# A change to a kernel

A Trainium2 kernel in Tile for eight cores. Each change is traced through the code before it is run; then its result is given, and at the end why.

## The inputs

From the reference program:

~~~python
D_MODEL = 1024
BATCH = 1
SEQ = 1024
DEPTH = 1
N_META = 16
BLOCK_Q = 128
EPS = 1e-6
NEG_INF = -1e30
SSM_WIDTH = D_MODEL // 2
SSM_GROUP = 16
SSM_GROUPS = SSM_WIDTH // SSM_GROUP
SSM_STATE = 64
DT_MIN = 1e-3
DT_MAX = 1e-1
ATT_HEADS = 4
QK_DIM = 64
V_DIM = 2 * QK_DIM
ATT_WIDTH = ATT_HEADS * V_DIM
QK_COLS = ATT_HEADS * 2 * QK_DIM
IN_COLS = SSM_WIDTH + 2 * QK_COLS + ATT_WIDTH + 2 * D_MODEL
SPLITS = (SSM_WIDTH,
          SSM_WIDTH + QK_COLS,
          SSM_WIDTH + 2 * QK_COLS,
          SSM_WIDTH + 2 * QK_COLS + ATT_WIDTH,
          SSM_WIDTH + 2 * QK_COLS + ATT_WIDTH + D_MODEL)
D_FF = ((8 * D_MODEL // 3 + 127) // 128) * 128
CONV_W = 3
kernel_name = 'hybrid_s5_diffattn_convffn_block'
~~~

The reference program's inputs, by name, type and shape, before any split over the cores:

~~~text
x: bfloat16 [1, 1024, 1024]
meta_tokens: bfloat16 [16, 1024]
norm1_g: bfloat16 [1, 1024]
w_in: bfloat16 [1, 1024, 4096]
ssm_a_re: bfloat16 [1, 32, 64]
ssm_a_im: bfloat16 [1, 32, 64]
ssm_log_dt: bfloat16 [1, 32]
ssm_b_re: bfloat16 [1, 32, 64, 16]
ssm_b_im: bfloat16 [1, 32, 64, 16]
ssm_c_re: bfloat16 [1, 32, 16, 64]
ssm_c_im: bfloat16 [1, 32, 16, 64]
ssm_d: bfloat16 [1, 32, 16]
ssm_glu_w: bfloat16 [1, 512, 512]
ssm_glu_b: bfloat16 [1, 512]
q_norm_g: bfloat16 [1, 64]
k_norm_g: bfloat16 [1, 64]
lam_q1: bfloat16 [1, 64]
lam_k1: bfloat16 [1, 64]
lam_q2: bfloat16 [1, 64]
lam_k2: bfloat16 [1, 64]
subln_g: bfloat16 [1, 128]
w_ssm_out: bfloat16 [1, 512, 1024]
w_att_out: bfloat16 [1, 512, 1024]
w_o: bfloat16 [1, 1024, 1024]
norm2_g: bfloat16 [1, 1024]
w_up: bfloat16 [1, 1024, 5632]
conv_w: bfloat16 [1, 3, 2816]
conv_b: bfloat16 [1, 2816]
w_down: bfloat16 [1, 2816, 1024]
~~~

## The kernel

This version passes the check below. Parts that the changes do not touch are left out, as marked.

~~~python
import math
from contextlib import ExitStack
import concourse.bass as bass
from concourse import mybir
BF = mybir.dt.bfloat16
F32 = mybir.dt.float32
HF = mybir.dt.float16
AF = mybir.ActivationFunctionType
ALU = mybir.AluOpType
AX = mybir.AxisListType
ALL = ("core_a", "core_b", "hbm")
GROUPS = [list(range(8))]
EPS = 1e-6
# ... lines 14 to 26 left out
def bc(ap, axis, n):
    a = ap.unsqueeze(axis)
    shape = list(a.shape)
    shape[axis] = n
    return a.broadcast_to(shape)
def kernel(tc, ins, outs):
    nc = tc.nc
    ET = mybir.EngineType
    region = ExitStack()
    region.enter_context(tc.manual_schedule(engines={ET.Activation, ET.SP, ET.Pool, ET.DVE, ET.PE}))
    out = outs[0]
    V, S, G, T = nc.vector, nc.scalar, nc.gpsimd, nc.tensor
    sy = nc.sync
    ds = bass.ds
    SET_EXP = "natural_log_exp_and_others"
    SET_GELU = "gelu_apprx_tanh_and_others"
    x = ins["x"][0]
    meta = ins["meta_tokens"]
    w_in = ins["w_in"][0]
    st = ExitStack()
    const = st.enter_context(tc.tile_pool(name="const", bufs=1))
    wp = st.enter_context(tc.tile_pool(name="wp", bufs=1))
    early = ExitStack()
    e1 = early.enter_context(tc.tile_pool(name="early1", bufs=1))
    mid = ExitStack()
    ep = mid.enter_context(tc.tile_pool(name="mid", bufs=1, side="right"))
    ek = mid.enter_context(tc.tile_pool(name="midk", bufs=2, side="right"))
    ident = const.tile([128, 128], BF, name="ident")
    identh = const.tile([128, 128], HF, name="identh")
    ones_bf = const.tile([128, 128], BF, name="ones_bf")
    pA = const.tile([128, 8], F32, name="pA")
    pB = const.tile([128, 8], F32, name="pB")
    pD = const.tile([128, 10], F32, name="pD")
# ... lines 60 to 65 stand in the diff
    xown_m = const.tile([64, 2, 1024], BF, name="xown_m")
    xown_h = const.tile([2, 1024], BF, name="xown_h")
    hown = const.tile([128, 8, 2, 65], HF, name="hown")
    sigs = const.tile([128, 8, 130], HF, name="sigs")
    siga = const.tile([128, 8, 130], HF, name="siga")
    ysend = const.tile([128, 8, 2, 65], BF, name="ysend")
    yrecv = const.tile([128, 8, 2, 65], BF, name="yrecv")
    asend8 = const.tile([128, 8, 65], BF, name="asend8")
    arecv = const.tile([128, 8, 65], BF, name="arecv")
    KB = 1024
    rec = wp.tile([128, 8, 1024], HF, name="rec", offset=20 * KB)
# ... lines 77 to 81 left out
    wst = e1.tile([128, 8, 384], BF, name="wst")
    wqkvh = e1.tile([128, 8, 448], HF, name="wqkvh")
# ... lines 84 to 89 left out
    hnT = e1.tile([128, 8, 1040], HF, name="hnT")
    wu = e1.tile([128, 8, 64], BF, name="wu")
    w_g = e1.tile([128, 8, 2048], BF, name="w_g")
    Wt = e1.tile([128, 4, 28, 16], BF, name="Wt")
    TB = e1.tile([128, 4, 2, 8, 16], BF, name="TB")
    pa = e1.tile([128, 28, 16], F32, name="pa")
    pb = e1.tile([128, 28, 16], F32, name="pb")
    pag = [e1.tile([128, 8, 16], F32, name="pag%d" % i) for i in range(2)]
# ... lines 98 to 101 left out
    prD = ep.tile([10, 128], BF, name="prD")
# ... lines 103 to 106 left out
    crow = ep.tile([64, 2, 2, 64], BF, name="crow")
    S.dma_start(out=prA[:], in_=ins["norm1_g"][0].rearrange("(m p) -> m p", p=128))
    pid = nc.partition_id()
    par = pid % 2
    opar = 1 - par
# ... lines 112 to 115 left out
    G.affine_select(out=ident[:], in_=ident[:], compare_op=ALU.not_equal, fill=1.0, base=0,
                    pattern=[[-1, 128]], channel_multiplier=1)
# ... lines 118 to 148 left out
    wk = w_in.rearrange("(k p) n -> p k n", p=128)
    sy.dma_start(out=xb[:], in_=xv[ds(pid // 4, 1), ds(pid % 4, 1)].rearrange("a b n d -> (a b n) d"))
    for t in range(3):
        sy.dma_start(out=wst[:, :, 128 * t:128 * t + 128], in_=wk[:, :, ds(512 + 512 * t + head * 128, 128)])
    for o in range(2):
        sy.dma_start(out=xm[8 * o:8 * o + 8, :], in_=mv[ds(par if o == 0 else opar, 1)][0])
    sy.dma_start(out=wu[:], in_=wk[:, :, ds(pid * 64, 64)])
    for h2 in range(2):
        sy.dma_start(out=bre[64 * h2:64 * h2 + 64], in_=ins["ssm_b_re"][0].rearrange("g s c -> s g c"))
        sy.dma_start(out=bim[64 * h2:64 * h2 + 64], in_=ins["ssm_b_im"][0].rearrange("g s c -> s g c"))
    sy.dma_start(out=crow[:, 0], in_=bc(ins["ssm_c_re"][0].rearrange("g c s -> (g c) s"), 1, 2))
    sy.dma_start(out=crow[:, 1], in_=bc(ins["ssm_c_im"][0].rearrange("g c s -> (g c) s"), 1, 2))
    sy.dma_start(out=prC[0:66, :], in_=ins["conv_w"][0].rearrange("j (m p) -> (j m) p", p=128))
    sy.dma_start(out=prC[66:88, :], in_=ins["conv_b"][0].rearrange("(m p) -> m p", p=128))
    sy.dma_start(out=prC[88:96, :], in_=ins["norm2_g"][0].rearrange("(m p) -> m p", p=128))
    sy.dma_start(out=prC[96:100, :], in_=ins["ssm_glu_b"][0].rearrange("(m p) -> m p", p=128))
    sy.dma_start(out=prC[100:101, :], in_=ins["subln_g"][:, :])
    xs = x.rearrange("(s two) d -> two s d", two=2)
    for a in range(2):
        sy.dma_start(out=xown_m[:, a, :], in_=xs[a, ds(pid * 64, 64)])
    sy.dma_start(out=hal_d[0, :, :], in_=meta[14:16, :])
# ... lines 170 to 175 stand in the diff
    V.tensor_copy(identh[:], ident[:])
    c01 = ep.tile([128, 2], F32, name="c01")
    V.memset(c01[:, 0:1], 0.0)
    V.memset(c01[:, 1:2], 1.0)
    V.tensor_copy(pf[:], c01[:, ds(par, 1)])
    opf = ep.tile([128, 1], F32, name="opf")
    V.tensor_scalar(opf[:], pf[:], -1.0, 1.0, op0=ALU.mult, op1=ALU.add)
# ... lines 183 to 186 left out
    V.tensor_copy(sl[:], slp[:, ds(head, 1)])
# ... lines 188 to 191 left out
    V.tensor_scalar(posB[:, 0:4], bc(nn[:, 0], 1, 4), pf[:], None, op0=ALU.add)
    V.tensor_scalar(posB[:, 4:8], bc(nn[:, 0], 1, 4), opf[:], None, op0=ALU.add)
    V.tensor_scalar(ind[:], nn[:], 15.0, None, op0=ALU.is_gt)
    V.tensor_scalar(tmp1[:], pf[:], -2.0, -15.0, op0=ALU.mult, op1=ALU.add)
# ... lines 196 to 199 left out
    masks = ep.tile([128, 2, 128], BF, name="masks")
# ... lines 201 to 212 left out
    pp = ps1.enter_context(tc.psum_pool(name="pp1", bufs=2))
    def ptile(pool, shape, dt, tag, bufs=None):
        return pool.tile(shape, dt, name=tag, tag=tag, **({"bufs": bufs} if bufs else {}))
    n1g = pA[:]
    n2g = pC[:, 88:96]
    glub = pC[:, 96:100]
    are = pB[:, 0:4]
    aim = pB[:, 4:8]
    dcol = pD[:, 0:4]
    kT = ep.tile([68, 2, 1040], HF, name="kT")
    qT = ep.tile([68, 2, 520], HF, name="qT")
    vt = ep.tile([128, 9, 192], BF, name="vt")
    hmeta = ep.tile([128, 8, 16], HF, name="hmeta")
    NP = lambda b: 16 if b == 8 else 128
    col0 = lambda b: (b // 4) * 520 + 8 + 128 * (b % 4)
    state = {}
    def norm(src, P, i):
        ss = ek.tile([128, 1], F32, name="ss")
        rr = ek.tile([128, 1], F32, name="rr")
        S.activation(sqj[:P, :], src[:P, :], AF.Square, accum_out=ss[:P, :])
        S.activation(rr[:P, :], ss[:P, :], AF.Ln, scale=1.0 / 1024, bias=epst[:P, :])
# ... lines 234 to 240 stand in the diff
    def fetch(b):
        R = (par if b < 4 else opar) * 4 + b % 4
        src = rec[:, ds(R, 1), :].rearrange("p a (k t) -> p (a k) t", k=8)
        return V.tensor_copy(hnT[:, :, col0(b):col0(b) + 128], src)
    def project(b):
# ... lines 246 to 252 stand in the diff
        state[b] = (P, n0, own, qps)
    def qk_norm(bs):
        P = NP(bs[0])
        nz = 4 if len(bs) == 1 else 6
        sq2 = scr[:, 0:384].rearrange("p (a d) -> p a d", a=6)
        s4 = ek.tile([128, 6], F32, name="s4")
        spans = []
        for b, o in zip(bs, (0, 4)):
            _, n0, own, qps = state[b]
            n = 4 - n0
            qv = qps[:, 0:256].rearrange("p (a d) -> p a d", a=4)
            spans.append((b, n0, o, n, qps, qv))
            S.activation(sq2[:P, o:o + n], qv[:P, n0:4], AF.Square)
        V.tensor_reduce(s4[:P, 0:nz], sq2[:P, 0:nz], axis=AX.X, op=ALU.add)
        for b, n0, o, n, qps, qv in spans:
            S.copy(vt[:P, b, :], qps[:P, 256:448])
        S.activation(s4[:P, 0:nz], s4[:P, 0:nz], AF.Ln, scale=1.0 / 64, bias=epst[:P, :])
        S.activation(s4[:P, 0:nz], s4[:P, 0:nz], AF.Exp, scale=-0.5)
        for b, n0, o, n, qps, qv in spans:
            V.tensor_tensor(qk_ext[:P, b, n0:4, 0:64], qv[:P, n0:4], bc(s4[:P, o:o + n], 2, 64), op=ALU.mult)
        tq = ptile(pp, [68, 6, 128], HF, "tq", 2)
        for b, n0, o, n, qps, qv in spans:
# ... lines 275 to 278 left out
    def qk_out(bs):
# ... lines 280 to 284 left out
        else:
            c0 = col0(bs[0])
            V.tensor_scalar(qT[:, :, c0:c0 + 128], tq[:, 0:2, :], gqk[:], None, op0=ALU.mult)
            V.tensor_copy(kvo[:, :, :, c0:c0 + 128], tq[:, 2:6, :].rearrange("p (o j) s -> p o j s", o=2))
    tp = norm(xb, 128, 0)
# ... lines 290 to 303 left out
    G.tensor_tensor(wqkvh[:, :, 384:448], wu[:], bc(n1g, 2, 64), op=ALU.mult)
# ... lines 305 to 311 left out
    Sel = ep.tile([128, 4, 224], BF, name="Sel")
    G.memset(Sel[:], 0.0)
    for m in range(4):
        G.tensor_copy(Sel[:, m, 96:128], ident[:, m:128:4])
    G.tensor_copy(E_sw[:], IJ[:, ds(par, 1), :].squeeze(1))
    def outer2(dst, e0, a0, e1_, a1, n, sub, e, A, B):
# ... lines 318 to 323 stand in the diff
    dt_ = ep.tile([128, 4], F32, name="dt_")
    adt = ep.tile([128, 4], F32, name="adt")
    th = ep.tile([128, 4], F32, name="th")
    rnd = ep.tile([128, 4], F32, name="rnd")
    th8 = ep.tile([128, 4], F32, name="th8")
    mag = ep.tile([128, 4, 44], F32, name="mag")
# ... lines 330 to 332 left out
    rot = ep.tile([128, 2, 4, 130], F32, name="rot", tag="rot")
    rotC, rotS = rot[:, 0], rot[:, 1]
    scr3 = scr[:].rearrange("p (g e) -> p g e", g=4)
    def fold(k):
        if k in (2, 5):
            S.activation(wqkvh[:, k, 0:384], wst[:, k, :], AF.Copy, scale=n1g[:, k:k + 1])
        else:
            V.tensor_scalar(wqkvh[:, k, 0:384], wst[:, k, :], n1g[:, k:k + 1], None, op0=ALU.mult)
    S.activation(dt_[:], ldt[:], AF.Exp)
# ... lines 342 to 355 left out
    for g in range(2):
        V.tensor_scalar(Pt[:, g, :], EX[:], th[:, g:g + 1], ph0[:], op0=ALU.mult, op1=ALU.add)
    V.tensor_scalar(rnd[:], th8[:], MAGIC, MAGIC, op0=ALU.add, op1=ALU.subtract)
    for g in range(2, 4):
        V.tensor_scalar(Pt[:, g, :], EX[:], th[:, g:g + 1], ph0[:], op0=ALU.mult, op1=ALU.add)
    V.tensor_tensor(th8[:], th8[:], rnd[:], op=ALU.subtract)
    V.tensor_scalar(sc44, Pt[:], MAGIC, MAGIC, op0=ALU.add, op1=ALU.subtract)
# ... lines 363 to 366 left out
    tp = norm(xm, 16, 1)
    for g in range(4):
        V.tensor_scalar(rotS[:, g, :], nvec[:], th8[:, g:g + 1], None, op0=ALU.mult)
    V.tensor_scalar(scr3, rotS, MAGIC, MAGIC, op0=ALU.add, op1=ALU.subtract)
    V.tensor_copy(hmeta[:], tp[:, :, 0:16])
    V.tensor_tensor(rotS, rotS, scr3, op=ALU.subtract)
    V.tensor_copy(hnT[:].rearrange("p k (o s) -> p k o s", o=2)[:, :, :, 0:8],
                  tp[:, :, 0:16].rearrange("p k (o s) -> p k o s", o=2))
    V.scalar_tensor_tensor(rotC, in0=rotS, scalar=-1.0, in1=rotS, op0=ALU.mult, op1=ALU.max)
# ... lines 376 to 411 stand in the diff
    G.tensor_scalar(lbr[64:128, :], Qt[64:128, :, 36], -1.0, None, op0=ALU.add)
    G.tensor_scalar(lbi[0:64, :], Qt[0:64, :, 36], -1.0, None, op0=ALU.mult)
    G.tensor_copy(lbi[64:128, :], Pt[64:128, :, 36])
    G.tensor_tensor(f_r[:], lbr[:], are, op=ALU.mult)
    G.tensor_tensor(t4[:], lbi[:], aim, op=ALU.mult)
    G.tensor_tensor(f_r[:], f_r[:], t4[:], op=ALU.add)
    G.tensor_tensor(f_r[:], f_r[:], den[:], op=ALU.mult)
    G.tensor_tensor(f_i[:], lbi[:], are, op=ALU.mult)
    G.tensor_tensor(t4[:], lbr[:], aim, op=ALU.mult)
    G.tensor_tensor(f_i[:], f_i[:], t4[:], op=ALU.subtract)
    G.tensor_tensor(f_i[:], f_i[:], den[:], op=ALU.mult)
    G.tensor_tensor(bbr[:], bre[:], bc(f_r[:], 2, 16), op=ALU.mult)
    G.tensor_tensor(t64[:], bim[:], bc(f_i[:], 2, 16), op=ALU.mult)
    G.tensor_tensor(bbr[:], bbr[:], t64[:], op=ALU.subtract)
    G.tensor_tensor(bbi[:], bim[:], bc(f_r[:], 2, 16), op=ALU.mult)
    G.tensor_tensor(t64[:], bre[:], bc(f_i[:], 2, 16), op=ALU.mult)
    G.tensor_tensor(bbi[:], bbi[:], t64[:], op=ALU.add)
    G.tensor_scalar(crs[:], c_r[:], sgn[:], None, op0=ALU.mult)
    G.tensor_scalar(cis[:], c_i[:], sgn[:], None, op0=ALU.mult)
    G.tensor_copy(CC[0:64], c_r[0:64])
    G.tensor_scalar(CC[64:128], c_i[64:128], -1.0, None, op0=ALU.mult)
    G.tensor_tensor(Pm[:], Pt[:, :, 0:28], bc(dmask[:], 1, 4), op=ALU.mult)
    G.tensor_tensor(Qm[:], Qt[:, :, 0:28], bc(dmask[:], 1, 4), op=ALU.mult)
    for g in range(4):
        PB, QB = Pt[:, g, 28:36], Qt[:, g, 28:36]
        outer2(TB[:, g, 0], PB, bbr[:, g], QB, bbi[:, g], 8, False, G, *pag)
        outer2(TB[:, g, 1], PB, bbi[:, g], QB, bbr[:, g], 8, True, G, *pag)
    for g in range(4):
# ... lines 440 to 450 stand in the diff
    qk_norm((1, 5))
    project(2)
    project(6)
    qk_out((0, 4))
    fetch(3)
    fetch(7)
    qk_norm((2, 6))
    project(3)
    project(7)
    qk_out((1, 5))
    lamp = ep.tile([64, 2], F32, name="lamp")
    V.tensor_tensor(lamp[:], pD[0:64, 6:10:2], pD[0:64, 7:10:2], op=ALU.mult)
    ones_f = ep.tile([64, 128], F32, name="ones_f")
    V.memset(ones_f[:], 1.0)
    lps = ptile(pp, [128, 2], F32, "w", 1)
    T.matmul(lps[:], lhsT=ones_f[:], rhs=lamp[:], start=True, stop=True)
    lame = ep.tile([128, 2], F32, name="lame")
    S.activation(lame[:], lps[:], AF.Exp)
    V.tensor_tensor(nlam[:], lame[:, 1:2], lame[:, 0:1], op=ALU.subtract)
    V.tensor_scalar(nlam[:], nlam[:], -(0.8 - 0.6), None, op0=ALU.add)
    tpc_ = ptile(pp, [128, 102], BF, "w", 1)
    T.transpose(tpc_[:, 0:101], prC[:], ident[0:101, 0:101])
# ... lines 473 to 480 stand in the diff
        if t == 0:
            tc.add_manual_dep(d.ins, first.ins.name,
                              mybir.DependencyInfo(mybir.DependencyClass.Sync, mybir.DependencyReason.DATA),
                              reason="loads behind the gather")
    sy.dma_start(out=w_glu[:], in_=ins["ssm_glu_w"][0].rearrange("(k p) n -> p k n", p=128))
    sy.dma_start(out=w_so[:], in_=ins["w_ssm_out"][0].rearrange("(k p) n -> p k n", p=128))
    sy.dma_start(out=w_ao[:], in_=ins["w_att_out"][0].rearrange("(k p) n -> p k n", p=128))
# ... lines 488 to 513 stand in the diff
        u_m = ep.tile([2, 4, 8, 16], BF, name="u_m")
        ups = w_([128, 8, 64], F32)
        for o in range(2):
            for m in range(4):
                for i in range(4):
                    T.matmul(ups[:, m * 2 + o, :], lhsT=Sel[:, m, 96 - 32 * i:224 - 32 * i],
                             rhs=vt[:, 4 * o + i, 128:192], start=(i == 0), stop=(i == 3))
        S.copy(u_sb[:].rearrange("p g t c -> p t g c"), ups[:].rearrange("p t (g c) -> p t g c", g=4))
        upm = w_([2, 8, 64], F32)
        for o in range(2):
            for m in range(4):
# ... lines 525 to 530 stand in the diff
            T.transpose(tu[:, g, 2:130], u_sb[:, g].rearrange("p t c -> p (t c)"), ident[:])
        V.tensor_copy(U[:], tu[:, :, 0:130])
    BT = ep.tile([128, 4, 2, 128], BF, name="BT")
    Mt = ep.tile([128, 4, 128], BF, name="Mt")
    zt = ep.tile([128, 4, 130], F32, name="zt")
    zs = ep.tile([128, 4, 130], F32, name="zs", tag="zy")
    Rt = ep.tile([128, 4, 130], F32, name="Rt")
    V1 = ep.tile([128, 4, 131], BF, name="V1")
    V2 = ep.tile([128, 4, 131], BF, name="V2")
    def ssm2():
        tpb = w_([128, 8, 128], BF)
        for g in range(4):
            for z in range(2):
                T.transpose(tpb[:, 2 * g + z, :], TB[:, g, z].rearrange("p a b -> p (a b)"), ident[:])
        S.copy(BT[:].rearrange("p g z s -> p (g z) s"), tpb[:])
        for gg in range(2):
            xp = w_([128, 2, 130], F32)
            xw = w_([128, 2, 130], F32)
            for g2 in range(2):
                g = 2 * gg + g2
                T.matmul(xp[:, g2, :], lhsT=BT[:, g, 0, :], rhs=U[:, g, :], start=True, stop=True)
                T.matmul(xw[:, g2, :], lhsT=BT[:, g, 1, :], rhs=U[:, g, :], start=True, stop=True)
# ... lines 553 to 559 stand in the diff
            for a in range(2):
                for m in range(4):
# ... lines 562 to 611 stand in the diff
    def att_meta():
        msf = ptile(p2, [128, 5, 2, 16], F32, "g", 1)
        for i in range(-1, 4):
            M = 8 if i < 0 else 128
            q0 = 0 if i < 0 else 8 + 128 * i
            for j in range(2):
                T.matmul(msf[:M, i + 1, j, :], lhsT=qT[:, j, q0:q0 + M], rhs=kv[:, j, :, 0:8], start=True, stop=(i >= 0))
                if i < 0:
                    T.matmul(msf[:M, 0, j, :], lhsT=ident[:M, :M], rhs=masks[:M, :, 0:8], start=False, stop=True)
        V.tensor_copy(msS[0:8, 0], msf[0:8, 0])
# ... lines 622 to 694 stand in the diff
        T.transpose(to[:, :M], on[:M, :], ident[:M, :M])
        if i < 0:
            V.tensor_scalar(asend8[:, 0, 0:1], to[:, 7:8], sub02[:], None, op0=ALU.mult)
        else:
            V.tensor_scalar(asend8[:, 2 * i:2 * i + 2, 1:65], to[:].rearrange("p (r s) -> p r s", r=2), sub02[:], None,
                            op0=ALU.mult)
# ... lines 701 to 729 stand in the diff
    late = ExitStack()
    lp = late.enter_context(tc.tile_pool(name="late", bufs=1, reuse_waits="tile"))
    lr = late.enter_context(tc.tile_pool(name="lateR", bufs=1, side="right", reuse_waits="tile"))
    ps4 = ExitStack()
    p4 = ps4.enter_context(tc.psum_pool(name="pp4", bufs=5, reuse_waits="tile"))
    p4d = ps4.enter_context(tc.psum_pool(name="pp4d", bufs=3, reuse_waits="tile"))
    w_up = []
    for c in range(11):
        t = lp.tile([128, 8, 2, 256], BF, name="w_up%d" % c, offset=8 * KB * c)
        for z in range(2):
            sy.dma_start(out=t[:, :, z, :], in_=wup[:, :, z, 256 * c:256 * c + 256])
        w_up.append(t)
    wdv = ins["w_down"][0].rearrange("(k p) n -> p k n", p=128)
    w_dn = []
    for c in range(2):
        t = lr.tile([128, 22, 512], BF, name="w_dn%d" % c)
        sy.dma_start(out=t[:], in_=wdv[:, :, 512 * c:512 * c + 512])
        w_dn.append(t)
# ... lines 748 to 755 left out
    r2 = lp.tile([128, 130], F32, name="r2", offset=B0 + 12000)
    hb = lp.tile([128, 4], F32, name="hb", offset=B0 + 12544)
    fin = lp.tile([128, 1024], BF, name="fin", offset=B0 + 12576)
    lk = lambda shape, dt, name, off, sz: [lp.tile(shape, dt, name="%s%d" % (name, i), offset=B0 + off + sz * i)
                                           for i in range(3)]
    am_ = lk([128, 3, 130], BF, "am", 12576, 800)
    sgt_ = lk([128, 130], BF, "sgt", 15040, 288)
# ... lines 763 to 769 stand in the diff
        V.tensor_scalar(dst[:], dst[:], 0.5, 0.5, op0=ALU.mult, op1=ALU.add)
    yv = yrecv[:].rearrange("p (t z) a s -> p t z (a s)", z=2)
    V.tensor_tensor(y512[:], yv[:, :, 0, :], yv[:, :, 1, :], op=ALU.add)
    for m in range(4):
        zp = ptile(p4, [128, 130], F32, "a")
        for k in range(4):
            T.matmul(zp[:], lhsT=w_glu[:, k, 128 * m:128 * m + 128], rhs=y512[:, k, :], start=(k == 0), stop=(k == 3))
        sgt = sgt_[m % 2]
# ... lines 778 to 784 stand in the diff
        for m in range(a, b):
            for k in range(4):
                T.matmul(so[:, m - a, :], lhsT=w_so[:, k, 128 * m:128 * m + 128], rhs=y2[:, k, :], start=(k == 0), stop=(k == 3))
        V.tensor_tensor(mix[:, a:b, :], so[:, 0:n, :], sigs[:, a:b, :], op=ALU.mult)
    for t, (a, b) in enumerate(trip):
        n = b - a
        ao = ptile(p4, [128, 3, 130], F32, "a")
# ... lines 792 to 796 left out
        V.tensor_tensor(am[:, 0:n, :], ao[:, 0:n, :], siga[:, a:b, :], op=ALU.mult)
        V.tensor_tensor(mix[:, a:b, :], mix[:, a:b, :], am[:, 0:n, :], op=ALU.add)
    for (a, b) in trip:
        n = b - a
        op_ = ptile(p4, [128, 3, 130], F32, "a")
        for m in range(a, b):
            o2 = op_[:, m - a, :].rearrange("p (a s) -> p a s", a=2)
            f = slice(128 * m, 128 * m + 128)
            for k in range(8):
                T.matmul(op_[:, m - a, :], lhsT=w_o[:, k, f], rhs=mix[:, k, :], start=(k == 0), stop=False)
            for z in range(2):
                T.matmul(o2[:, z, 1:65], lhsT=xown_m[:, z, f], rhs=ident[0:64, 0:64], start=False, stop=False)
            T.matmul(o2[:, :, 0], lhsT=xown_h[:, f], rhs=ident[0:2, 0:2], start=False, stop=True)
        V.tensor_copy(h2T[:, a:b, :].rearrange("p m (s a) -> p m a s", a=2),
                      op_[:, 0:n, :].rearrange("p m (a s) -> p m a s", a=2))
        S.activation(h2s[:, a:b, :], h2T[:, a:b, :], AF.Square)
# ... lines 813 to 821 stand in the diff
    ups = {}
    def ffn_up(m):
        wt = w_up[m // 2]
        c0 = (m % 2) * 128
        ap_ = ptile(p4, [128, 2, 130], F32, "a")
        for z in range(2):
            for k in range(8):
                T.matmul(ap_[:, z, :], lhsT=wt[:, k, z, c0:c0 + 128], rhs=h2g[:, k, :], start=(k == 0), stop=(k == 7))
        cv = cv_[m % 3]
        S.activation(cv[:], ap_[:, 0, 2:130], AF.Identity, scale=cw(2, m), bias=pC[:, 66 + m:67 + m])
        V.scalar_tensor_tensor(cv[:], in0=ap_[:, 0, 1:129], scalar=cw(1, m), in1=cv[:], op0=ALU.mult, op1=ALU.add)
        V.scalar_tensor_tensor(cv[:], in0=ap_[:, 0, 0:128], scalar=cw(0, m), in1=cv[:], op0=ALU.mult, op1=ALU.add)
        ups[m] = (ap_, cv)
    def ffn_act(m):
        ap_, cv = ups[m]
        gl = gl_[m % 3]
        S.activation(gl[:], cv[:], AF.Gelu_apprx_tanh)
# ... lines 839 to 845 left out
    for c, (c0, n) in enumerate(((0, 512), (512, 256), (768, 256))):
        dp = ptile(p4d, [128, 512], F32, "d")
        for m in range(n // 128):
            f = c0 // 128 + m
            T.matmul(dp[:, 128 * m:128 * m + 128], lhsT=h2T[:, f, 2:130], rhs=ident[:], start=(m == 0), stop=False,
                     skip_group_check=True)
# ... lines 852 to 856 left out
        with tc.collective(replica_groups=GROUPS, shared_outs=[ev], sems=1, stream="out%d" % c) as cc:
            (sem,) = cc.sems
            inc = cc.remote_dma_broadcast_einops(ev, fin[:, c0:c0 + n], remote_sem=sem, repeat="R p f -> S p R f")
            cc.wait_inc(sem, inc, acquire=[ev])
        sy.dma_start(out=ov[:, :, c0:c0 + n], in_=ev)
# ... lines 862 to 865 left out
~~~

## The check

Each version is built for the chip and then run in the instruction-level simulator with its race detector on. The run must end, and the outputs must be finite and agree with the reference within bounds. A version can fail by a data race, a semaphore race, a deadlock, NaN or inf, wrong values, a read of memory that it has not written, or a refusal by the build. The simulator fills memory that was never written with NaN and refuses most reads of bytes that still belong to an earlier tile. Tile gives a tile its slot at its first write; tiles of one tag take their slots in the order in which the code first writes them, while other ready work may be reordered; a deadlock over slots is found when the kernel is built.

## Change 1, to the kernel above

~~~diff
--- before.py
+++ after.py
@@ -60,6 +60,7 @@
     pC = const.tile([128, 101], F32, name="pC")
     pf = const.tile([128, 1], F32, name="pf")
     epst = const.tile([128, 1], F32, name="epst")
+    mhalf = const.tile([128, 1], F32, name="mhalf")
     sub02 = const.tile([128, 1], F32, name="sub02")
     gqk = const.tile([68, 1], F32, name="gqk")
     nlam = const.tile([128, 1], F32, name="nlam")
@@ -170,6 +171,7 @@
     sy.dma_start(out=hal_d[1:8, :, :], in_=x[0:896, :].rearrange("(r t) d -> r t d", t=128)[:, 126:128, :])
     wup = ins["w_up"][0].rearrange("(k p) (z n) -> p k z n", p=128, z=2)
     V.memset(epst[:], EPS)
+    V.memset(mhalf[:], -0.5)
     hpi = ep.tile([128, 1], F32, name="hpi")
     V.memset(hpi[:], TWO_PI / 4)
     V.memset(ones_bf[:], 1.0)
@@ -234,7 +236,7 @@
         S.activation(rr[:P, :], rr[:P, :], AF.Exp, scale=-0.5)
         xn = xns[i]
         V.tensor_scalar(xn[:P, :], src[:P, :], rr[:P, :], None, op0=ALU.mult)
-        tp = ptile(pp, [128, 8, 128], HF, "tp", 1)
+        tp = ptile(pp, [128, 8, 128], HF, "mm", 5)
         for k in range(8):
             T.transpose(tp[:, k, :P], xn[:P, 128 * k:128 * k + 128], identh[:P, :P])
         return tp
@@ -246,7 +248,7 @@
         P = NP(b)
         own = b < 4 or b == 8
         f0, n0 = (0, 0) if own else (128, 2)
-        qps = ptile(pp, [128, 448], F32, "mm", 4)
+        qps = ptile(pp, [128, 448], F32, "mm", 5)
         for k in range(8):
             l = hmeta[:, k, :] if b == 8 else hnT[:, k, col0(b):col0(b) + 128]
             T.matmul(qps[:P, f0:448], lhsT=l, rhs=wqkvh[:, k, f0:448], start=(k == 0), stop=(k == 7))
@@ -318,6 +320,17 @@
         e.tensor_tensor(A[:, 0:n, :], bc(e0, 2, 16), bc(a0, 1, n), op=ALU.mult)
         e.tensor_tensor(B[:, 0:n, :], bc(e1_, 2, 16), bc(a1, 1, n), op=ALU.mult)
         e.tensor_tensor(dst, A[:, 0:n, :], B[:, 0:n, :], op=ALU.subtract if sub else ALU.add)
+    small = lambda n: ep.tile([128, 4], F32, name=n)
+    lbr, lbi, den, f_r, f_i, t4 = [small(n) for n in ("lbr", "lbi", "den", "f_r", "f_i", "t4")]
+    med = lambda n, dt=F32: ep.tile([128, 4, 16], dt, name=n)
+    bbr, bbi, t64, crs, cis = [med(n) for n in ("bbr", "bbi", "t64", "crs", "cis")]
+    CC = med("CC", BF)
+    CT = ep.tile([128, 2, 4, 8, 16], BF, name="CT")
+    Pm = ep.tile([128, 4, 28], F32, name="Pm")
+    Qm = ep.tile([128, 4, 28], F32, name="Qm")
+    c_r = ep.tile([128, 4, 16], F32, name="c_r")
+    c_i = ep.tile([128, 4, 16], F32, name="c_i")
+    V.memset(gqk[64:68, :], 1.0)
     tpb_ = ptile(pp, [128, 8], BF, "w", 1)
     T.transpose(tpb_[:], prB[:], ident[0:8, 0:8])
     V.tensor_copy(pB[:], tpb_[:])
@@ -376,36 +389,28 @@
     for t, z, b in ((Pt, TWO_PI, 0.0), (Qt, -TWO_PI, hpi[:]), (rotS, TWO_PI, 0.0), (rotC, -TWO_PI, hpi[:])):
         S.activation(t[:], t[:], AF.Sin, scale=z, bias=b)
     S.preload_act_table_set(SET_EXP)
+    warm = ptile(pp, [128, 512], F32, "mm", 5)
+    for _ in range(12):
+        T.matmul(warm[:, 0:384], lhsT=ident[:], rhs=wst[:, 0, :], start=True, stop=True)
+    tpd = ptile(pp, [128, 144], BF, "w", 1)
+    T.transpose(tpd[:, 0:10], prD[:], ident[0:10, 0:10])
+    for z in range(2):
+        T.transpose(tpd[:, 16 + 64 * z:80 + 64 * z], crow[:, z].rearrange("p a b -> p (a b)"), ident[0:64, 0:64])
     project(8)
     first = fetch(0)
     project(0)
     fetch(4)
     project(4)
     fetch(1)
-    tpd_ = ptile(pp, [128, 10], BF, "w", 1)
-    T.transpose(tpd_[:], prD[:], ident[0:10, 0:10])
-    V.tensor_copy(pD[:], tpd_[:])
-    V.memset(gqk[:], 1.0)
-    V.tensor_tensor(gqk[0:64, :], pD[0:64, 4:5], pD[0:64, 5:6], op=ALU.mult)
-    V.tensor_scalar(gqk[0:64, :], gqk[0:64, :], 0.125, None, op0=ALU.mult)
-    c_r = ep.tile([128, 4, 16], F32, name="c_r")
-    c_i = ep.tile([128, 4, 16], F32, name="c_i")
-    for z, dst in ((0, c_r), (1, c_i)):
-        tpc = ptile(pp, [128, 64], BF, "w", 1)
-        T.transpose(tpc[:], crow[:, z].rearrange("p a b -> p (a b)"), ident[0:64, 0:64])
-        V.tensor_copy(dst[:].rearrange("p g c -> p (g c)"), tpc[:])
-    small = lambda n: ep.tile([128, 4], F32, name=n)
-    lbr, lbi, den, f_r, f_i, t4 = [small(n) for n in ("lbr", "lbi", "den", "f_r", "f_i", "t4")]
-    med = lambda n, dt=F32: ep.tile([128, 4, 16], dt, name=n)
-    bbr, bbi, t64, crs, cis = [med(n) for n in ("bbr", "bbi", "t64", "crs", "cis")]
-    CC = med("CC", BF)
-    CT = ep.tile([128, 2, 4, 8, 16], BF, name="CT")
-    Pm = ep.tile([128, 4, 28], F32, name="Pm")
-    Qm = ep.tile([128, 4, 28], F32, name="Qm")
+    V.tensor_copy(pD[:], tpd[:, 0:10])
     V.tensor_tensor(den[:], are, are, op=ALU.mult)
     V.tensor_tensor(t4[:], aim, aim, op=ALU.mult)
+    V.tensor_copy(c_r[:].rearrange("p g c -> p (g c)"), tpd[:, 16:80])
     V.tensor_tensor(den[:], den[:], t4[:], op=ALU.add)
+    V.tensor_tensor(gqk[0:64, :], pD[0:64, 4:5], pD[0:64, 5:6], op=ALU.mult)
+    V.tensor_copy(c_i[:].rearrange("p g c -> p (g c)"), tpd[:, 80:144])
     V.reciprocal(den[:], den[:])
+    V.tensor_scalar(gqk[0:64, :], gqk[0:64, :], 0.125, None, op0=ALU.mult)
     G.tensor_tensor(Pt[:], Pt[:], mag[:], op=ALU.mult)
     G.tensor_tensor(Qt[:], Qt[:], mag[:], op=ALU.mult)
     G.tensor_scalar(lbr[0:64, :], Pt[0:64, :, 36], -1.0, None, op0=ALU.add)
@@ -440,11 +445,11 @@
         PC, QC = Pt[:, g, 36:44], Qt[:, g, 36:44]
         outer2(CT[:, 0, g], PC, crs[:, g], QC, cis[:, g], 8, False, G, *pag)
         outer2(CT[:, 1, g], QC, crs[:, g], PC, cis[:, g], 8, True, G, *pag)
+    project(1)
     qk_norm((8,))
-    project(1)
     fetch(5)
+    project(5)
     qk_norm((0, 4))
-    project(5)
     qk_out((8,))
     fetch(2)
     fetch(6)
@@ -473,8 +478,24 @@
     V.tensor_copy(pC[:], tpc_[:, 0:101])
     V.tensor_scalar(masks[:, 1, :], dif[:], -1e30, None, op0=ALU.mult)
     V.tensor_scalar(sub02[:], pC[:, 100:101], 1.0 - (0.8 - 0.6), None, op0=ALU.mult)
+    hv = hown[:].rearrange("p k a s -> p k (a s)")
+    for a in range(2):
+        off = (par if a == 0 else opar) * 520 + (7 + pid * 64)
+        V.tensor_tensor(hown[:, :, a, :], hnT[:, :, ds(off, 65)], bc(n1g, 2, 65), op=ALU.mult)
+    trip = [(0, 3), (3, 6), (6, 8)]
+    def gate(z, t):
+        a, b = trip[t]
+        dst = (sigs, siga)[z]
+        gp = ptile(*gpool)
+        for m in range(a, b):
+            for k in range(8):
+                c0 = z * 1024 + m * 128
+                T.matmul(gp[:, m - a, :], lhsT=w_g[:, k, c0:c0 + 128], rhs=hv[:, k, :], start=(k == 0), stop=(k == 7))
+        S.copy(dst[:, a:b, :], gp[:, 0:b - a, :])
+    gpool = (pp, [128, 3, 130], F32, "w", 1)
     qk_norm((3, 7))
     qk_out((2, 6))
+    gate(0, 0)
     qk_out((3, 7))
     for t in range(4):
         d = sy.dma_start(out=w_g[:, :, 512 * t:512 * t + 512], in_=wk[:, :, 2048 + 512 * t:2560 + 512 * t])
@@ -488,26 +509,11 @@
     sy.dma_start(out=w_o[:], in_=ins["w_o"][0].rearrange("(k p) n -> p k n", p=128))
     sy.dma_start(out=xown_h[:], in_=hal_d[ds(pid, 1), :, :].squeeze(0))
     ps1.close()
-    region.close()
-    region.enter_context(tc.manual_schedule(engines={ET.Activation, ET.SP}))
     ps2 = ExitStack()
     p2 = ps2.enter_context(tc.psum_pool(name="pp2", bufs=1, reuse_waits="tile"))
     w_ = lambda shape, dt: ptile(p2, shape, dt, "w", 3)
     kv = kT[:].rearrange("p j (o s) -> p j o s", o=2)
-    for a in range(2):
-        off = (par if a == 0 else opar) * 520 + (7 + pid * 64)
-        V.tensor_tensor(hown[:, :, a, :], hnT[:, :, ds(off, 65)], bc(n1g, 2, 65), op=ALU.mult)
-    hv = hown[:].rearrange("p k a s -> p k (a s)")
-    trip = [(0, 3), (3, 6), (6, 8)]
-    def gate(z, t):
-        a, b = trip[t]
-        dst = (sigs, siga)[z]
-        gp = ptile(p2, [128, 3, 130], F32, "g", 1)
-        for m in range(a, b):
-            for k in range(8):
-                c0 = z * 1024 + m * 128
-                T.matmul(gp[:, m - a, :], lhsT=w_g[:, k, c0:c0 + 128], rhs=hv[:, k, :], start=(k == 0), stop=(k == 7))
-        S.copy(dst[:, a:b, :], gp[:, 0:b - a, :])
+    gpool = (p2, [128, 3, 130], F32, "g", 1)
     U = ep.tile([128, 4, 130], BF, name="U")
     def ssm1():
         u_sb = ep.tile([128, 4, 8, 16], BF, name="u_sb", tag="uy")
@@ -525,6 +531,8 @@
                 T.matmul(upm[:, m * 2 + o, :], lhsT=ident[0:16, 8 * o + m:8 * o + m + 5:4], rhs=vt[0:16, 8, 128:192],
                          start=True, stop=True)
         S.copy(u_m[:].rearrange("p g t c -> p t g c"), upm[:].rearrange("p t (g c) -> p t g c", g=4))
+        return u_sb, u_m
+    def ssm1b(u_sb, u_m):
         tu = w_([128, 4, 132], BF)
         for g in range(4):
             T.transpose(tu[:, g, 0:2], u_m[:, g].rearrange("p t c -> p (t c)"), ident[0:2, 0:2])
@@ -553,7 +561,15 @@
             sl2 = slice(2 * gg, 2 * gg + 2)
             V.tensor_tensor(zt[:, sl2], xp[:], rotC[:, sl2], op=ALU.mult)
             V.tensor_tensor(zs[:, sl2], xw[:], rotS[:, sl2], op=ALU.mult)
-        G.tensor_tensor(zt[:], zt[:], zs[:], op=ALU.add)
+            V.tensor_tensor(zt[:, sl2], zt[:, sl2], zs[:, sl2], op=ALU.add)
+        for g in range(4):
+            V.tensor_tensor_scan(Rt[:, g, :], mag[:, g, 43:44].broadcast_to([128, 130]), zt[:, g, :], 0.0,
+                                 ALU.mult, ALU.add)
+        G.memset(V1[:, :, 0:1], 0.0)
+        G.memset(V2[:, :, 0:1], 0.0)
+        G.tensor_tensor(V1[:, :, 1:131], Rt[:], rotC[:], op=ALU.mult)
+        V.tensor_tensor(V2[:, :, 1:131], Rt[:], rotS[:], op=ALU.mult)
+    def ssm2b():
         Wv = Wt[:].rearrange("p g (a i o) c -> p g a (i o c)", a=2, o=2)
         mps = w_([128, 4, 128], F32)
         for g in range(4):
@@ -562,50 +578,39 @@
                     c0 = (2 * m + a) * 16
                     T.matmul(mps[:, g, c0:c0 + 16], lhsT=Wv[:, g, a, 32 * (3 - m):32 * (7 - m)], rhs=CC[:, g, :],
                              start=True, stop=True)
+        for g in range(4):
             V.scalar_tensor_tensor(Mt[:, g, :], in0=E_sw[:], scalar=dcol[:, g:g + 1], in1=mps[:, g, :],
                                    op0=ALU.mult, op1=ALU.add)
-        for g in range(4):
-            V.tensor_tensor_scan(Rt[:, g, :], mag[:, g, 43:44].broadcast_to([128, 130]), zt[:, g, :], 0.0,
-                                 ALU.mult, ALU.add)
-        G.memset(V1[:, :, 0:1], 0.0)
-        G.memset(V2[:, :, 0:1], 0.0)
-        G.tensor_tensor(V1[:, :, 1:131], Rt[:], rotC[:], op=ALU.mult)
-        V.tensor_tensor(V2[:, :, 1:131], Rt[:], rotS[:], op=ALU.mult)
+    def wt(g, e, A, B):
+        outer2(Wt[:, g], Pm[:, g], bbr[:, g], Qm[:, g], bbi[:, g], 28, False, e, A, B)
     def a2a(recv_t, send_t, stream):
         with tc.collective(replica_groups=GROUPS, shared_outs=[recv_t], sems=1, stream=stream) as cc:
             (sem,) = cc.sems
             inc = cc.remote_dma_broadcast_einops(recv_t, send_t, remote_sem=sem, rearrange="R P S F -> S P R F")
             cc.wait_inc(sem, inc, acquire=[recv_t])
-    def ssm3():
-        ypad = ep.tile([65, 2, 8, 2, 64], BF, name="ypad", tag="rot")
-        yg = ep.tile([65, 2, 8, 64], BF, name="yg", tag="uy")
-        yTt = ep.tile([128, 2, 520], BF, name="yTt", tag="zy")
-        ypss = []
-        for hf in range(2):
-            yps = w_([65, 4, 128], F32)
-            for g in range(4):
-                c = slice(65 * hf, 65 * hf + 65)
-                T.matmul(yps[:, g, :], lhsT=U[:, g, c], rhs=Mt[:, g, :], start=True, stop=False)
-                T.matmul(yps[:, g, :], lhsT=V1[:, g, c], rhs=CT[:, 0, g].rearrange("p t c -> p (t c)"), start=False, stop=False)
-                T.matmul(yps[:, g, :], lhsT=V2[:, g, c], rhs=CT[:, 1, g].rearrange("p t c -> p (t c)"), start=False, stop=True)
-            ypss.append(yps)
-        S.preload_act_table_set(SET_GELU)
-        for hf in range(2):
-            S.activation(yg[:, hf].rearrange("p t (g c) -> p g t c", g=4),
-                         ypss[hf][:].rearrange("p g (t c) -> p g t c", t=8), AF.Gelu_apprx_tanh)
-        S.preload_act_table_set(SET_EXP)
-        V.tensor_scalar(ypad[:, :, :, 0, :], yg[:], opf[0:65, :], None, op0=ALU.mult)
-        G.tensor_scalar(ypad[:, :, :, 1, :], yg[:], pf[0:65, :], None, op0=ALU.mult)
-        for a in range(2):
-            ty = w_([128, 4, 2, 66], BF)
-            for m in range(4):
-                for hf in range(2):
-                    T.transpose(ty[:, m, hf, 0:65], ypad[:, hf, m * 2 + a].rearrange("p a b -> p (a b)"),
-                                ident[0:65, 0:65])
-            V.tensor_copy(yTt[:, a].rearrange("p (h n m) -> p m h n", m=4, h=2), ty[:, :, :, 0:65])
-            G.tensor_copy(ysend[:, :, a, 1:65], yTt[:, a, 8:520].rearrange("p (r s) -> p r s", r=8))
-            G.tensor_copy(ysend[:, :, a, 0:1], yTt[:, a, 7:456:64].unsqueeze(2))
-        a2a(yrecv[:].rearrange("p r a s -> p r (a s)"), ysend[:].rearrange("p r a s -> p r (a s)"), "ssm")
+    ypad = ep.tile([65, 2, 8, 2, 64], BF, name="ypad", tag="rot")
+    yg = ep.tile([65, 2, 8, 64], BF, name="yg", tag="uy")
+    yTt = ep.tile([128, 2, 520], BF, name="yTt", tag="zy")
+    def ssm3a(hf):
+        yps = w_([65, 4, 128], F32)
+        for g in range(4):
+            c = slice(65 * hf, 65 * hf + 65)
+            T.matmul(yps[:, g, :], lhsT=U[:, g, c], rhs=Mt[:, g, :], start=True, stop=False)
+            T.matmul(yps[:, g, :], lhsT=V1[:, g, c], rhs=CT[:, 0, g].rearrange("p t c -> p (t c)"), start=False, stop=False)
+            T.matmul(yps[:, g, :], lhsT=V2[:, g, c], rhs=CT[:, 1, g].rearrange("p t c -> p (t c)"), start=False, stop=True)
+        S.activation(yg[:, hf].rearrange("p t (g c) -> p g t c", g=4),
+                     yps[:].rearrange("p g (t c) -> p g t c", t=8), AF.Gelu_apprx_tanh)
+        V.tensor_scalar(ypad[:, hf, :, 0, :], yg[:, hf], opf[0:65, :], None, op0=ALU.mult)
+        V.tensor_scalar(ypad[:, hf, :, 1, :], yg[:, hf], pf[0:65, :], None, op0=ALU.mult)
+    def ssm3b(a):
+        ty = w_([128, 4, 2, 66], BF)
+        for m in range(4):
+            for hf in range(2):
+                T.transpose(ty[:, m, hf, 0:65], ypad[:, hf, m * 2 + a].rearrange("p a b -> p (a b)"),
+                            ident[0:65, 0:65])
+        V.tensor_copy(yTt[:, a].rearrange("p (h n m) -> p m h n", m=4, h=2), ty[:, :, :, 0:65])
+        G.tensor_copy(ysend[:, :, a, 1:65], yTt[:, a, 8:520].rearrange("p (r s) -> p r s", r=8))
+        G.tensor_copy(ysend[:, :, a, 0:1], yTt[:, a, 7:456:64].unsqueeze(2))
     stt = {}
     msS = ep.tile([128, 5, 2, 16], F32, name="msS")
     mxm = ep.tile([128, 5, 2], F32, name="mxm")
@@ -622,73 +627,93 @@
         V.tensor_copy(msS[:, 1:5], msf[:, 1:5])
         V.tensor_reduce(mxm[0:8, 0, :], msS[0:8, 0], axis=AX.X, op=ALU.max, negate=True)
         V.tensor_reduce(mxm[:, 1:5, :], msS[:, 1:5], axis=AX.X, op=ALU.max, negate=True)
-    def att_scores(i):
-        M = 8 if i < 0 else 128
-        q0 = 0 if i < 0 else 8 + 128 * i
-        nb = i + 1
-        W = 128 * nb
-        mx = ek.tile([128, 2], F32, name="mx") if nb else mxm[:, 0, :]
-        ls = ek.tile([128, 2, 2], F32, name="ls")
-        pm = ek.tile([128, 2, 16], BF, name="pm")
-        msf = msS[:, i + 1]
-        ptj = []
-        for j in range(2):
-            if nb:
-                sp = ptile(p2, [128, 2, 512], F32, "sp", 2)
-                for o in range(2):
-                    T.matmul(sp[:, o, 0:W], lhsT=qT[:, j, q0:q0 + M], rhs=kv[:, j, o, 8:8 + W], start=True, stop=False,
-                             skip_group_check=True)
-                    T.matmul(sp[:, o, W - 128:W], lhsT=ident[:], rhs=masks[:, o, :], start=False, stop=True,
-                             skip_group_check=True)
-                V.tensor_reduce(mx[:, j:j + 1], sp[:, :, 0:W], axis=AX.XY, op=ALU.max, negate=True)
-                V.tensor_tensor(mx[:, j:j + 1], mx[:, j:j + 1], mxm[:, i + 1, j:j + 1], op=ALU.min)
-                pt = ek.tile([128, 2, 512], BF, name="pt%d" % j, bufs=2)
-                S.activation(pt[:, :, 0:W], sp[:, :, 0:W], AF.Exp, bias=mx[:M, j:j + 1], accum_out=ls[:M, 0, j:j + 1])
-                ptj.append(pt)
-            S.activation(pm[:M, j, :], msf[:M, j, :], AF.Exp, bias=mx[:M, j:j + 1], accum_out=ls[:M, 1, j:j + 1])
+    tile_m = lambda i: 8 if i < 0 else 128
+    def sc(i, j):
+        if i not in stt:
+            stt[i] = {"sp": {}, "pt": {}, "mx": ek.tile([128, 2], F32, name="mx"),
+                      "ls": ek.tile([128, 2, 2], F32, name="ls"), "pm": ek.tile([128, 2, 16], BF, name="pm")}
+        if i < 0:
+            return
+        q0 = 8 + 128 * i
+        W = 128 * (i + 1)
+        sp = ptile(p2, [128, 2, 512], F32, "sp", 2)
+        for o in range(2):
+            T.matmul(sp[:, o, 0:W], lhsT=qT[:, j, q0:q0 + 128], rhs=kv[:, j, o, 8:8 + W], start=True, stop=False,
+                     skip_group_check=True)
+            T.matmul(sp[:, o, W - 128:W], lhsT=ident[:], rhs=masks[:, o, :], start=False, stop=True,
+                     skip_group_check=True)
+        stt[i]["sp"][j] = sp
+    def rmax(i, j):
+        d = stt[i]
+        mx, W = d["mx"], 128 * (i + 1)
+        V.tensor_reduce(mx[:, j:j + 1], d["sp"][j][:, :, 0:W], axis=AX.XY, op=ALU.max, negate=True)
+        V.tensor_tensor(mx[:, j:j + 1], mx[:, j:j + 1], mxm[:, i + 1, j:j + 1], op=ALU.min)
+    def expo(i, j):
+        d = stt[i]
+        M = tile_m(i)
+        ls, pm = d["ls"], d["pm"]
+        b = mxm[:M, 0, j:j + 1] if i < 0 else d["mx"][:, j:j + 1]
+        if i >= 0:
+            W = 128 * (i + 1)
+            pt = ek.tile([128, 2, 512], BF, name="pt%d" % j, bufs=2)
+            S.activation(pt[:, :, 0:W], d["sp"][j][:, :, 0:W], AF.Exp, bias=b, accum_out=ls[:, 0, j:j + 1])
+            d["pt"][j] = pt
+        S.activation(pm[:M, j, :], msS[:M, i + 1, j, :], AF.Exp, bias=b, accum_out=ls[:M, 1, j:j + 1])
+    def diag(i):
+        d = stt[i]
+        M = tile_m(i)
+        ls = d["ls"]
         rl = ek.tile([128, 2], F32, name="rl")
-        if nb:
+        dg = ek.tile([128, 2, 128], BF, name="dg")
+        if i >= 0:
             V.tensor_tensor(rl[:M, :], ls[:M, 0, :], ls[:M, 1, :], op=ALU.add)
             V.reciprocal(rl[:M, :], rl[:M, :])
         else:
             V.reciprocal(rl[:M, :], ls[:M, 1, :])
-        V.tensor_tensor(rl[:M, 1:2], rl[:M, 1:2], nlam[:M, :], op=ALU.mult)
-        dg = ek.tile([128, 2, 128], BF, name="dg")
+        V.tensor_scalar(dg[:M, 0, :M], ident[:M, :M], rl[:M, 0:1], None, op0=ALU.mult)
+        V.tensor_scalar(dg[:M, 1, :M], ident[:M, :M], rl[:M, 1:2], nlam[:M, :], op0=ALU.mult, op1=ALU.mult)
+        d["dg"] = dg
+    def trans(i, e0=None):
+        d = stt[i]
+        M = tile_m(i)
+        nb = i + 1
+        dg = d["dg"]
+        wTm = ek.tile([16, 128], BF, name="wTm")
+        wT = ek.tile([128, 2, 4, 128], BF, name="wT")
+        d["wT"] = (wTm, wT)
+        for o in range(2 if nb else 0):
+            tw = w_([128, 4, 128], F32)
+            for b in range(nb):
+                for j in range(2):
+                    T.matmul(tw[:, b, :], lhsT=d["pt"][j][:, o, 128 * b:128 * b + 128], rhs=dg[:, j, :],
+                             start=(j == 0), stop=(j == 1))
+            if o == 0:
+                S.copy(wT[:, o, 0:nb, :], tw[:, 0:nb, :])
+            else:
+                V.tensor_copy(wT[:, o, 0:nb, :], tw[:, 0:nb, :])
+        b2 = w_([128, 128], F32)
         for j in range(2):
-            V.tensor_scalar(dg[:M, j, :M], ident[:M, :M], rl[:M, j:j + 1], None, op0=ALU.mult)
-        stt[i] = (ptj, pm, dg)
-    def att_out(i):
-        M = 8 if i < 0 else 128
+            T.matmul(b2[0:16, :M], lhsT=d["pm"][:M, j, :], rhs=dg[:M, j, :M], start=(j == 0), stop=(j == 1))
+        V.tensor_copy(wTm[:, :M], b2[0:16, :M])
+    def pv(i):
+        d = stt[i]
+        M = tile_m(i)
         nb = i + 1
-        ptj, pm, dg = stt[i]
-        b2 = w_([128, 128], F32)
-        wTm = ek.tile([16, 128], BF, name="wTm")
-        for j in range(2):
-            T.matmul(b2[0:16, :M], lhsT=pm[:M, j, :], rhs=dg[:M, j, :M], start=(j == 0), stop=(j == 1))
-        V.tensor_copy(wTm[:, :M], b2[0:16, :M])
-        wT = ek.tile([128, 2, 4, 128], BF, name="wT")
-        if nb:
-            for o in range(2):
-                tw = w_([128, 4, 128], F32)
-                for b in range(nb):
-                    for j in range(2):
-                        T.matmul(tw[:, b, :], lhsT=ptj[j][:, o, 128 * b:128 * b + 128], rhs=dg[:, j, :],
-                                 start=(j == 0), stop=(j == 1))
-                if o == 0:
-                    S.copy(wT[:, o, 0:nb, :], tw[:, 0:nb, :])
-                else:
-                    V.tensor_copy(wT[:, o, 0:nb, :], tw[:, 0:nb, :])
+        wTm, wT = d["wT"]
         ops = w_([128, 128], F32)
-        T.matmul(ops[:M, :], lhsT=wTm[:, :M], rhs=vt[0:16, 8, 0:128], start=True, stop=(nb == 0))
         for o in range(2):
             for b in range(nb):
-                T.matmul(ops[:], lhsT=wT[:, o, b, :], rhs=vt[:, o * 4 + b, 0:128], start=False,
-                         stop=(o == 1 and b == nb - 1))
+                T.matmul(ops[:], lhsT=wT[:, o, b, :], rhs=vt[:, o * 4 + b, 0:128], start=(o == 0 and b == 0), stop=False)
+        T.matmul(ops[:M, :], lhsT=wTm[:, :M], rhs=vt[0:16, 8, 0:128], start=(nb == 0), stop=True)
         osq = ek.tile([128, 128], F32, name="osq")
         oss = ek.tile([128, 1], F32, name="oss")
         S.activation(osq[:M, :], ops[:M, :], AF.Square, accum_out=oss[:M, :])
-        S.activation(oss[:M, :], oss[:M, :], AF.Ln, scale=1.0 / 128, bias=epst[:M, :])
-        S.activation(oss[:M, :], oss[:M, :], AF.Exp, scale=-0.5)
+        G.tensor_scalar(oss[:M, :], oss[:M, :], 1.0 / 128, EPS, op0=ALU.mult, op1=ALU.add)
+        G.tensor_tensor(oss[:M, :], oss[:M, :], mhalf[:M, :], op=ALU.pow)
+        d["o"] = (ops, oss)
+    def fin_att(i):
+        M = tile_m(i)
+        ops, oss = stt[i]["o"]
         on = ek.tile([128, 128], BF, name="on")
         V.tensor_scalar(on[:M, :], ops[:M, :], oss[:M, :], None, op0=ALU.mult)
         to = w_([128, 128], BF)
@@ -701,29 +726,77 @@
             n = 2 if i < 3 else 1
             V.tensor_scalar(asend8[:, 2 * i + 1:2 * i + 1 + n, 0:1],
                             to[:, 63:64 * n:64].unsqueeze(2), sub02[:], None, op0=ALU.mult)
+    for e in range(0, 28, 7):
+        outer2(Wt[:, 3, e:e + 7], Pm[:, 3, e:e + 7], bbr[:, 3], Qm[:, 3, e:e + 7], bbi[:, 3], 7, False, G, *pag)
     att_meta()
-    att_scores(-1)
-    att_scores(0)
-    ssm1()
-    gate(0, 0)
+    sc(0, 0)
+    sc(0, 1)
+    rmax(0, 0)
+    expo(0, 0)
+    rmax(0, 1)
+    expo(0, 1)
+    sc(-1, 0)
+    expo(-1, 0)
+    expo(-1, 1)
+    u2 = ssm1()
+    sc(1, 0)
+    rmax(1, 0)
+    expo(1, 0)
+    diag(0)
+    diag(-1)
+    sc(1, 1)
+    rmax(1, 1)
+    trans(0)
+    trans(-1)
+    expo(1, 1)
+    ssm1b(*u2)
     gate(0, 1)
-    for g in range(4):
-        outer2(Wt[:, g], Pm[:, g], bbr[:, g], Qm[:, g], bbi[:, g], 28, False, V, pa, pb)
+    pv(0)
+    pv(-1)
+    sc(2, 0)
+    rmax(2, 0)
+    expo(2, 0)
+    diag(1)
+    sc(2, 1)
+    rmax(2, 1)
+    fin_att(0)
+    fin_att(-1)
+    trans(1)
+    expo(2, 1)
+    gate(0, 2)
     ssm2()
-    att_out(-1)
-    gate(0, 2)
-    att_scores(1)
+    pv(1)
+    sc(3, 0)
+    rmax(3, 0)
+    expo(3, 0)
+    diag(2)
+    sc(3, 1)
+    rmax(3, 1)
+    fin_att(1)
+    trans(2)
+    expo(3, 1)
     gate(1, 0)
-    att_out(0)
+    wt(0, V, pa, pb)
+    wt(1, V, pa, pb)
+    pv(2)
+    S.preload_act_table_set(SET_GELU)
+    diag(3)
+    trans(3)
+    fin_att(2)
+    wt(2, V, pa, pb)
     gate(1, 1)
-    att_scores(2)
+    pv(3)
+    ssm2b()
+    fin_att(3)
+    ssm3a(0)
+    ssm3a(1)
     gate(1, 2)
-    ssm3()
-    att_out(1)
-    att_scores(3)
-    att_out(2)
-    att_out(3)
+    ssm3b(0)
+    ssm3b(1)
+    a2a(yrecv[:].rearrange("p r a s -> p r (a s)"), ysend[:].rearrange("p r a s -> p r (a s)"), "ssm")
     a2a(arecv[:], asend8[:], "att")
+    region.close()
+    region.enter_context(tc.manual_schedule(engines={ET.Activation, ET.SP}))
     ps2.close()
     mid.close()
     early.close()
@@ -763,7 +836,6 @@
     cv_ = lk([128, 128], F32, "cv", 12576 + 2048, 512)
     gl_ = lk([128, 128], BF, "gl", 12576 + 2048 + 1536, 256)
     every = lp.tile([128, 8, 1024], BF, name="every", offset=0)
-    S.preload_act_table_set(SET_GELU)
     V.tensor_scalar(hb[:], glub, 0.5, None, op0=ALU.mult)
     for dst in (sigs, siga):
         S.activation(dst[:], dst[:], AF.Tanh, scale=0.5)
@@ -778,7 +850,6 @@
         S.activation(sgt[:], zp[:], AF.Tanh, scale=0.5, bias=hb[:, m:m + 1])
         V.tensor_scalar(sgt[:], sgt[:], 0.5, 0.5, op0=ALU.mult, op1=ALU.add)
         V.tensor_tensor(y2[:, m, :], y512[:, m, :], sgt[:], op=ALU.mult)
-    S.preload_act_table_set(SET_EXP)
     for (a, b) in trip:
         n = b - a
         so = ptile(p4, [128, 3, 130], F32, "a")
@@ -813,9 +884,8 @@
     nps = ptile(p4, [128, 130], F32, "a")
     for k in range(8):
         T.matmul(nps[:], lhsT=ones_bf[:], rhs=h2s[:, k, :], start=(k == 0), stop=(k == 7))
-    S.activation(r2[:], nps[:], AF.Ln, scale=1.0 / 1024, bias=epst[:])
-    S.activation(r2[:], r2[:], AF.Exp, scale=-0.5)
-    S.preload_act_table_set(SET_GELU)
+    V.tensor_scalar(r2[:], nps[:], 1.0 / 1024, EPS, op0=ALU.mult, op1=ALU.add)
+    G.tensor_tensor(r2[:], r2[:], mhalf[:].broadcast_to([128, 130]), op=ALU.pow)
     V.tensor_tensor(h2g[:], h2T[:], bc(n2g, 2, 130), op=ALU.mult)
     V.tensor_tensor(h2g[:], h2g[:], bc(r2[:], 1, 8), op=ALU.mult)
     cw = lambda j, m: pC[:, 22 * j + m:22 * j + m + 1]
~~~

### Trace

1. Hunks in order.
   - `mhalf` [128,1] F32 joins `const` and is memset to -0.5.
   - `norm`'s `tp` moves to tag "mm", and "mm" grows from 4 to 5 in `pp`.
   - The small SSM tiles and the `gqk[64:68]` memset move earlier.
   - `warm` matmuls on "mm"; `tpd` [128,144] BF on "w" merges three transposes.
   - `project`/`qk_norm` calls are reordered.
   - `hown`, `hv`, `trip` and `gate` move in front of `qk_norm((3, 7))`. `gpool` becomes `(pp, ..., "w", 1)`, and `gate(0, 0)` is called between `qk_out((2, 6))` and `qk_out((3, 7))`. Later `gpool` is rebound to p2 "g".
   - `region.close()` moves to after the all-to-alls, so all five engines stay in manual order.
   - `ssm1`, `ssm2` and `ssm3` are split, the `Wt` work is split, and `ypad`/`yg`/`yTt` are named earlier.
   - Attention becomes `sc`, `rmax`, `expo`, `diag`, `trans`, `pv`, `fin_att`. Rsqrt becomes GpSimd `pow`, and table preloads are removed.

2. PSUM totals. Is there room in `pp`? The visible tags were tp 1, mm 4, w 1, tq 2, which makes 8 banks; now they are mm 5, w 1, tq 2, also 8. `tp` is 8*128*2 = 2048 bytes, one bank. `gp` is 3*130*4 = 1560 bytes, one bank. p2 holds w 3, sp 2 tiles of 4096 bytes (4 banks) and g 1: 8 banks. Both fit.

3. `mhalf` and `pow`. `V.memset(mhalf[:], -0.5)` precedes both uses. `oss`, `r2` and `mhalf` are in SBUF. The Trainium skill's PSUM page says GpSimd cannot touch PSUM; the one reader of `nps` is `V.tensor_scalar`, and `oss` comes from the ScalarE accumulator in SBUF. No PSUM operand reaches G here.

4. `tpd`. Writes cover columns 0:10, 16:80 and 80:144; reads are 0:10, 16:80, 80:144. Ranges agree. `gqk` rows 64:68 come from the early memset, and rows 0:64 are written by the multiply of `pD` columns 4 and 5 before the 0.125 scale, ahead of `qk_out`. `warm` reads `wst[:, 0, :]`, loaded by three DMAs of 128 columns each, 384 in all. Nothing is unwritten there.

5. Inputs of the moved `gate(0, 0)`. Its operands are `hv` and `w_g`.
   - `hv` views `hown`, written by `V.tensor_tensor(hown[:, :, a, :], hnT[:, :, ds(off, 65)], ...)` for a = 0, 1. `hnT` has its 16 meta columns from `V.tensor_copy(hnT[:]...)` and its eight blocks from `fetch`; `fetch(3)` and `fetch(7)` stand before `project(3)`. For pid 7 the offset is at most 520 + 7 + 448 = 975, and 975 + 65 = 1040, the end of `hnT`. `hv` is written.
   - `w_g`: for z = 0, t = 0, `a, b = 0, 3`. First trip m = 0, k = 0 reads `w_g[:, 0, 0:128]`; a middle trip m = 1, k = 4 reads `w_g[:, 4, 128:256]`; the last trip m = 2, k = 7 reads `w_g[:, 7, 256:384]`. Who writes these columns first?

6. The printed writer is `d = sy.dma_start(out=w_g[:, :, 512 * t:512 * t + 512], ...)`, in `for t in range(4)`. It stands after `qk_out((3, 7))`, hence after `gate(0, 0)`. Its t = 0 trip is the one that fills 0:512, and the four trips cover 0:2048, the whole tile. No other printed line writes `w_g`. Before the change every `gate` call stood behind this loop; now one stands in front.

7. Could dependency tracking turn the order round? Dependencies come from the access history as the code is traced: a read recorded before the only write has no producer, and the later DMA gets a write-after-read edge on the matmuls. The manual dependency goes between `d` and `first`, the fetch(0) copy, and names nothing of gate. So 24 matmuls read `w_g` before its first write. The tile gets its slot at its first write, so at this read it has no contents at all. This does not depend on schedule. Left-out lines could in principle write `w_g`; the full-width loop gives them no reason to.

8. Manual order and slots in the new attention. Does `expo(1, 0)` lock up? `pm` has 2 buffers and this is the third first write after tiles 0 and -1, so it awaits the b2 matmul of `trans(0)` on PE. That trans takes w slots for tw0, tw1 and b2: three, with ssm1's two copied out by S before `expo(1, 0)`. b2 thus runs without awaiting `S.copy(wT...)`, which follows `expo(1, 0)` on ACT. `diag(0)` needs only `expo(0, *)`, and `sc(1, 1)` needs sp freed by `expo(0, 1)`. It advances.

9. `pv(0)` and `pv(-1)` hold two w slots until `fin_att`; between them come only `sc`, `rmax`, `expo` and `diag`, which take none, and `to` takes the third. `pv(2)` holds one across `trans(3)`, whose tw0, tw1 and b2 share the remaining two through the copies on S and V. From a free pool that advances. A strict rotation of slots would be worse, but the free pool is what is described.

10. Shared tags. `yg` and `u_sb` share "uy", and `yg` is named earlier but first written in `ssm3a`, after `ssm1`'s writes and `ssm1b`'s reads. `ypad` on "rot" is first written after `V1`/`V2` have read `rotC`/`rotS`. `yTt` on "zy" is written after `zs` is consumed. First writes follow reads in all three.

11. Other values. `Wt` groups 0 to 2 come from `wt` and group 3 from the four 7-row slices, all before `ssm2b`. In `pv`, the first o = 0, b = 0 matmul starts the group and the `wTm` one stops it; for i = -1 the `wTm` matmul starts it. `mx` of tile -1 is never written, but `expo` picks `mxm[:M, 0, ...]` there. These hold.

12. Weighing. The certain fault is step 6: `gate(0, 0)` reads columns 0:384 of `w_g` ahead of the only visible load. It precedes all attention code and holds on every schedule. The slot orders of steps 8 and 9 are a lesser, merely possible deadlock. The forecast is a refusal over a read of never-written memory; NaN through `sigs` would be the same fault seen later.

Verdict before the run: it reads memory that it has not written, or goes out of bounds (chance of passing: 5 in 100).

### Result

The version read memory that it had not written, or went out of bounds.

~~~text
concourse.bass_interp.WorkerFailure: Worker process crashed during simulation: 1 (exit code 1), 2 (exit code 1), 3 (exit code 1), 4 (exit code 1), 5 (exit code 1), 6 (exit code 1), 7 (exit code 1), 8 (exit code 1)
Worker 1 raised RuntimeError: Attempt to read data for sbuf tensor w_g_149 (id: 44) accessed memory that's uninitialized
(The other workers' errors are in this exception's `raised`, and on stderr.)
~~~

## Trying a fix

Step 6 found this: the message's uninitialized `w_g_149` (id 44) is `w_g`, of which `gate(0, 0)` reads columns 0:384. The repair puts the four loads in front and keeps the gate between `qk_out((2, 6))` and `qk_out((3, 7))`. Every later gate already follows them.

~~~diff
--- before.py
+++ after.py
@@ -496,6 +496,4 @@
     qk_norm((3, 7))
     qk_out((2, 6))
-    gate(0, 0)
-    qk_out((3, 7))
     for t in range(4):
         d = sy.dma_start(out=w_g[:, :, 512 * t:512 * t + 512], in_=wk[:, :, 2048 + 512 * t:2560 + 512 * t])
@@ -504,4 +502,6 @@
                               mybir.DependencyInfo(mybir.DependencyClass.Sync, mybir.DependencyReason.DATA),
                               reason="loads behind the gather")
+    gate(0, 0)
+    qk_out((3, 7))
     sy.dma_start(out=w_glu[:], in_=ins["ssm_glu_w"][0].rearrange("(k p) n -> p k n", p=128))
     sy.dma_start(out=w_so[:], in_=ins["w_ssm_out"][0].rearrange("(k p) n -> p k n", p=128))
~~~

The loop fills columns 0:2048 before the gate is traced, so its matmuls wait for the load. Besides earlier DMAs, that load waits for `first`, an earlier VectorE copy, so PE's wait closes no cycle, and the order on SP is unchanged. No tile or bank is added. The risk is a second fault in the attention or SSM code that the crash hid; the slot orders there, recounted, seem to advance. Chance of passing: 77 in 100.

The patched version passed the check.

The pass confirms that `gate(0, 0)` had lacked its producer. It was no run on a chip, and it does not test the other hunks one by one. The patch cures the fault: the matmuls now wait for the load that writes what they read. It gives up no part of the change. Moving `gate(0, 0)` behind the loop would also serve, but would lose its place between the two `qk_out` calls.

## Why change 1 failed

Tile takes dependencies from the access history in traced order, so in straight-line code like this, with no manual dependency on a later write, a read can wait only for writes already traced. That decides the case on every schedule. In the kernel before the change, the load loop preceded all `gate` calls, and this protected them.

A chip would be harmed (not run): the matmuls would use whatever bytes lay in SBUF, giving wrong `sigs[:, 0:3, :]`, which enters `mix`.

The trace in hindsight. Steps 5 to 7 decided it and hold. Step 7 leaned on left-out lines ("could in principle write `w_g`"); the failing run shows that they had not initialized all the bytes read. The possible deadlock of steps 8 and 9 is also settled: the failing version was built and reached simulation, and the patched version keeps those slot orders and ran through.

To carry over. When a change moves a consumer call earlier in traced code, find the writes, by load or by compute, that fill the bytes it reads of each operand, and check that they are still traced in front of the call. In straight-line code, with no manual dependency on a later write, a write traced afterwards cannot supply that read.
